# A change to a kernel

A Trainium2 kernel in Tile for eight cores. Each change is traced through the code before it is run; then its result is given, and at the end why.

## The inputs

From the reference program:

~~~python
D_MODEL = 1024
BATCH = 1
SEQ = 512
DEPTH = 2
D_MIX = D_MODEL
A_WIDTH = D_MIX // 2
B_WIDTH = D_MIX - A_WIDTH
A_HEADS = 4
A_HEAD_DIM = A_WIDTH // A_HEADS
CHUNK = 128
B_HEADS = 4
B_VAL_DIM = B_WIDTH // B_HEADS
B_KEY_DIM = B_VAL_DIM // 2
QK_WIDTH = B_HEADS * B_KEY_DIM
GATE_RANK = 16
GATE_NORMALIZER = 16.0
N_IN = 2 * A_WIDTH + 2 * QK_WIDTH + 2 * B_WIDTH + 2 * GATE_RANK
D_FF = 2816
CONV_WIDTH = 3
EPS = 1e-6
kernel_name = "hybrid_gmlp_gla_convffn_encoder"
_drawn_inputs = setup_float32
def setup_float32(seed: int = 0) -> dict:
    key = jax.random.key(0)
    ks = jax.random.split(key, 20)
    f32 = jnp.float32
    nrm = lambda k, shape, scale: jax.random.normal(k, shape, f32) * scale
    return {
        "x": nrm(ks[0], (BATCH, SEQ, D_MODEL), 1.0),
        "g_mix": 1.0 + nrm(ks[1], (DEPTH, D_MODEL), 0.02),
        "w_in": nrm(ks[2], (DEPTH, D_MODEL, N_IN), D_MODEL ** -0.5),
        "w_s": nrm(ks[3], (DEPTH, A_HEADS, CHUNK, CHUNK), CHUNK ** -0.5),
        "b_s": 1.0 + nrm(ks[4], (DEPTH, A_HEADS, CHUNK), 0.1),
        "ln_g": 1.0 + nrm(ks[5], (DEPTH, A_HEADS, A_HEAD_DIM), 0.02),
        "ln_b": nrm(ks[6], (DEPTH, A_HEADS, A_HEAD_DIM), 0.02),
        "w_gate_f": nrm(ks[7], (DEPTH, GATE_RANK, QK_WIDTH), GATE_RANK ** -0.5),
        "b_gate_f": nrm(ks[8], (DEPTH, QK_WIDTH), 0.1),
        "w_gate_b": nrm(ks[9], (DEPTH, GATE_RANK, QK_WIDTH), GATE_RANK ** -0.5),
        "b_gate_b": nrm(ks[10], (DEPTH, QK_WIDTH), 0.1),
        "g_gla": 1.0 + nrm(ks[11], (DEPTH, B_HEADS, B_VAL_DIM), 0.02),
        "w_out": nrm(ks[12], (DEPTH, D_MIX, D_MODEL), D_MIX ** -0.5),
        "g_ffn": 1.0 + nrm(ks[13], (DEPTH, D_MODEL), 0.02),
        "w_up": nrm(ks[14], (DEPTH, D_MODEL, 2 * D_FF), D_MODEL ** -0.5),
        "conv_w": nrm(ks[15], (DEPTH, CONV_WIDTH, 2 * D_FF), CONV_WIDTH ** -0.5),
        "conv_b": nrm(ks[16], (DEPTH, 2 * D_FF), 0.02),
        "w_down": nrm(ks[17], (DEPTH, D_FF, D_MODEL), D_FF ** -0.5),
        "g_final": 1.0 + nrm(ks[18], (D_MODEL,), 0.02),
    }
def setup_float32(seed=0):
    import zlib
    import numpy as np
    out = dict(_drawn_inputs(seed))
    spreads = {}
    factors = {'ln_g': 4.7,
     'ln_b': 4.745,
     'b_gate_f': 3.6,
     'b_gate_b': 3.343,
     'g_gla': 5.315,
     'g_ffn': 2.988,
     'conv_b': 3.093,
     'g_final': 2.906}
    for name, (base, spread) in spreads.items():
        noise = np.random.default_rng([zlib.crc32(name.encode()), seed]).standard_normal(out[name].shape)
        drawn = base * np.exp(spread * noise) if base else spread * noise
        out[name] = __import__('jax').numpy.asarray(drawn.astype(out[name].dtype))
    for name, factor in factors.items():
        out[name] = (out[name] * factor).astype(out[name].dtype)
    return out
def setup_inputs():
    return {k: jnp.asarray(v).astype(jnp.bfloat16) for k, v in setup_float32(0).items()}
~~~

## The kernel

This version passes the check below. Parts that the changes do not touch are left out, as marked.

~~~python
import ml_dtypes
import numpy as np
import concourse.bass as bass
from concourse import mybir
S = 512
HW_TILES = ((0, 128), (128, 128), (256, 96))
D_FF = 2816
EPS = 1e-6
ALL8 = ("core_a", "core_b", "hbm")
HEAD = ("core_a", "core_b")
LNEXP = "natural_log_exp_and_others"
GELU = "gelu_and_others"
def input_shard_spec():
    return {
# ... lines 15 to 17 left out
        "g_final": (ALL8,),
# ... lines 19 to 22 left out
        "ln_g": (None, HEAD, None),
        "ln_b": (None, HEAD, None),
# ... lines 25 to 30 left out
def _tables():
    bf = ml_dtypes.bfloat16
    ident = np.eye(128, dtype=np.float32).astype(bf)
# ... lines 34 to 37 left out
    masks = np.concatenate([mf, mf, mb, mb], axis=1).astype(bf)
# ... lines 39 to 51 left out
    return ident, masks, tab.reshape(2, 128, 30)
def kernel(tc, ins, outs):
    nc = tc.nc
    bf = mybir.dt.bfloat16
    f32 = mybir.dt.float32
    i32 = mybir.dt.int32
    A = mybir.ActivationFunctionType
    O = mybir.AluOpType
    out = outs[0]
    PE, ACT, DVE, POOL, SP = nc.tensor, nc.scalar, nc.vector, nc.gpsimd, nc.sync
# ... lines 62 to 65 left out
    pid_sp = nc.sync.partition_id()
    pid_v = nc.vector.partition_id()
    half_sp = pid_sp % 2
    head_sp = pid_sp // 2
# ... lines 70 to 75 stand in the diff
        cst = es.enter_context(tc.sbuf_pool(name="cst", bufs=1))
        big = es.enter_context(tc.sbuf_pool(name="big", bufs=1))
        wk = es.enter_context(tc.sbuf_pool(name="wk", bufs=2))
        wk1 = es.enter_context(tc.sbuf_pool(name="wk1", bufs=1))
        psp = es.enter_context(tc.psum_pool(name="psp", bufs=8))
        def ps(name, dt=f32):
            if dt == f32:
                return psp.tile([128, 512], f32, name=name, tag="ps")
            return psp.tile([128, 1024], dt, name=name, tag="ps")
        E = mybir.EngineType
        es.enter_context(
            tc.manual_schedule(engines={E.PE, E.Activation, E.DVE, E.SP, E.Pool})
        )
        ACT.preload_act_table_set(LNEXP)
        wz = cst.tile([128, 512], bf, name="wz")
        DVE.memset(wz[:], 0.0)
        def warm(n):
            p = ps("warm")
            for _ in range(n):
                PE.matmul(p[:], wz[:, 0:128], wz[:], start=True, stop=True)
        warm(6)
        xin = cst.tile([128, 4, 128], bf, name="xin")
        SP.dma_start(out=xin[:], in_=ins["x"][0].rearrange("(n p) c -> p n c", p=128))
        vga = cst.tile([2, 128], bf, name="vga")
        ACT.dma_start(out=vga[:], in_=ins["g_mix"][:, :])
        ident = cst.tile([128, 128], bf, name="ident")
        SP.dma_start(out=ident[:], in_=ident_d[:, :])
        wkr, wq2, wv, wva, wu, wg = [], [], [], [], [], []
        wgate, wo, wupg, wupv, wdn = [], [], [], [], []
        for l in range(2):
            wkr.append(big.tile([128, 8, 96], bf, name=f"wkr{l}"))
            wq2.append(big.tile([128, 8, 128], bf, name=f"wq2{l}"))
            wva.append(big.tile([128, 8, 128], bf, name=f"wva{l}"))
            wv.append(big.tile([128, 8, 128], bf, name=f"wv{l}"))
            wu.append(big.tile([128, 8, 128], bf, name=f"wu{l}"))
            wg.append(big.tile([128, 8, 128], bf, name=f"wg{l}"))
            wo.append(big.tile([128, 2, 4, 128], bf, name=f"wo{l}"))
            wupg.append(big.tile([128, 8, 352], bf, name=f"wupg{l}"))
# ... lines 114 to 129 stand in the diff
                POOL.tensor_copy(ap, src)
        def load_gate(l, eng):
            eng.dma_start(out=wgate[l][64:80, 0:64], in_=ins["w_gate_f"][l])
            eng.dma_start(out=wgate[l][80:96, 64:128], in_=ins["w_gate_b"][l])
            eng.dma_start(out=wgate[l][97:98, 0:64], in_=ins["b_gate_f"][l][None, :])
            eng.dma_start(out=wgate[l][97:98, 64:128], in_=ins["b_gate_b"][l][None, :])
        def load_kr(l, src=None):
            after(wkr[l][0:1, 0, 0:1], src)
            SP.dma_start(out=wkr[l][:, :, 64:96], in_=win[l][:, :, 2560:2592])
            SP.dma_start(out=wkr[l][:, :, 0:64], in_=win[l][:, :, bass.ds(head_sp * 64 + 1280, 64)])
        def load_seg(t, l, off, src=None):
            after(t[0:1, 0, 0:1], src)
            SP.dma_start(out=t[:], in_=win[l][:, :, bass.ds(head_sp * 128 + off, 128)])
        def load_u(l, src=None):
            load_seg(wu[l], l, 0, src)
        def load_va(l, src=None):
            load_seg(wva[l], l, 512, src)
        def load_q(l, src=None):
            after(wq2[l][0:1, 0, 0:1], src)
            SP.dma_start(out=wq2[l][:, :, 0:64], in_=win[l][:, :, bass.ds(head_sp * 64 + 1024, 64)])
        def load_v(l, src=None):
            load_seg(wv[l], l, 1536, src)
        def load_g(l, src=None):
            load_seg(wg[l], l, 2048, src)
        def load_wo(l, src=None):
            after(wo[l][0:1, 0, 0, 0:1], src)
            SP.dma_start(
                out=wo[l][:], in_=ins["w_out"][l].rearrange("(a h p) c -> p a h c", a=2, h=4)
            )
        def load_up(l, src=None):
            w = ins["w_up"][l].rearrange("(k p) c -> p k c", p=128)
            after(wupg[l][0:1, 0, 0:1], src)
            SP.dma_start(out=wupg[l][:], in_=w[:, :, bass.ds(pid_sp * 352, 352)])
            SP.dma_start(out=wupv[l][:], in_=w[:, :, bass.ds(pid_sp * 352 + D_FF, 352)])
        def load_dn(l, src=None):
            d = ins["w_down"][l].rearrange("(r q) c -> q r c", r=8)
            after(wdn[l][0:1, 0, 0, 0:1], src)
# ... lines 167 to 173 stand in the diff
        DVE.memset(ones_e[:], 1.0 / 128)
        eps = cst.tile([128, 1], f32, name="eps")
        DVE.memset(eps[:], EPS)
        c8 = cst.tile([8, 128], bf, name="c8")
        DVE.memset(c8[:], 1.0 / 1024)
        sgn = cst.tile([128, 2], f32, name="sgn")
# ... lines 180 to 191 left out
        shared = (
            [t[:] for t in xg_all[:2] + ss_all + mix_all] + [t[:] for t in hid_all] + [fss_all[:]]
        )
        NSEM = 4 * 4 + 2 * 2 + 2 * 4 + 4
# ... lines 196 to 201 stand in the diff
            sem_i[0] += 1
            inc = cc.remote_dma_broadcast_einops(dst, src, repeat=pattern, remote_sem=sem)
            cc.wait_inc(sem, inc, acquire=[acquire])
        def rsqrt(dst, src, tmp):
            ACT.activation(tmp, src, A.Ln, bias=eps[0 : src.shape[0], :])
            ACT.activation(dst, tmp, A.Exp, scale=-0.5)
        def send_x(i, add):
            ssrs = []
            sqs = []
            for hf in range(2):
                xg = wk.tile([128, 256], bf, name="xg")
                x_new = add(hf, xg)
                bcast(xg_all[i][:, hf], xg[:], "R p f -> S p R f", xg_all[i][:, hf])
                sq = wk.tile([128, 256], bf, name="sq")
                ACT.activation(sq[:], x_new[:], A.Square)
                sqs.append(sq)
            warm(2)
            for hf in range(2):
                pss = ps("pss")
                PE.matmul(pss[0:1, 0:256], ones[:, 0:1], sqs[hf][:], start=True, stop=True)
# ... lines 222 to 224 left out
                warm(1 if hf == 0 else 3)
            return xg
        def add_into(xT, pxs, g):
            xTg = [wk1.tile([128, 256], f32, name=f"xTg{hf}") for hf in range(2)]
            xn = [wk.tile([128, 256], f32, name=f"xT{hf}") for hf in range(2)]
            for hf in range(2):
                POOL.tensor_scalar(xTg[hf][:], xT[hf][:], g, None, O.mult)
            def add(hf, xg):
                DVE.scalar_tensor_tensor(xg[:], pxs[hf][:, 0:256], g, xTg[hf][:], O.mult, O.add)
                DVE.tensor_tensor(xn[hf][:], pxs[hf][:, 0:256], xT[hf][:], O.add)
                return xn[hf]
            return xn, add
        def recv_rstd(i, hf, rstd):
            prs = ps("prs")
            PE.matmul(prs[:, 0:256], c8[:], ss_all[i][:, hf], start=True, stop=True)
            rln = wk.tile([128, 256], f32, name="rln")
            rsqrt(rstd[:, hf], prs[:, 0:256], rln[:])
        px0 = ps("xT0", bf)
        for n in range(4):
            PE.transpose(px0[:, n * 128 : (n + 1) * 128], xin[:, n, :], ident[:])
        pga = ps("vgaT", bf)
        PE.transpose(pga[:, 0:2], vga[:], ident[0:2, 0:2])
        cga = cst.tile([128, 2], f32, name="cga")
        DVE.tensor_copy(cga[:], pga[:, 0:2])
        xT = [wk.tile([128, 256], f32, name=f"xT{hf}") for hf in range(2)]
        def first(hf, xg):
            src = px0[:, hf * 256 : hf * 256 + 256]
            DVE.tensor_scalar(xg[:], src, cga[:, 0:1], None, O.mult)
            DVE.tensor_copy(xT[hf][:], src)
# ... lines 254 to 264 stand in the diff
        SP.dma_start(
            out=tab[:],
            in_=tab_d[bass.ds(half_sp, 1), :, :].rearrange("o p (t k) -> (o p) t k", t=5),
        )
        ws_raw = cst.tile([128, 2, 128], bf, name="ws_raw")
# ... lines 270 to 282 stand in the diff
            SP.dma_start(
                out=cw[l * 4 : l * 4 + 3],
                in_=ins["conv_w"][l].rearrange("t (g c) -> t g c", g=2)[:, :, bass.ds(off, 352)],
            )
            SP.dma_start(
                out=cw[l * 4 + 3 : l * 4 + 4],
                in_=ins["conv_b"][l : l + 1].rearrange("t (g c) -> t g c", g=2)[:, :, bass.ds(off, 352)],
# ... lines 290 to 325 stand in the diff
            for gv in range(2):
                for j, (o, n) in enumerate(HW_TILES):
                    PE.transpose(
                        p[0:n, (gv * 3 + j) * 8 : (gv * 3 + j) * 8 + 8], cw[:, gv, o : o + n], ident[0:8, 0:8]
                    )
            for gv in range(2):
                for lo, hi, n in ((0, 2, 128), (2, 3, 96)):
                    DVE.tensor_scalar(
# ... lines 334 to 337 left out
                        O.mult,
                    )
            for lo, hi, n in ((0, 2, 128), (2, 3, 96)):
                DVE.tensor_scalar(cgh[0:n, lo:hi, :], cwT[0:n, 0, lo:hi, 3:8:4], 0.5, None, O.mult)
        def gate_diag(l):
            t = wk1.tile([128, 3, 3, 128], bf, name="dg")
            for j, (o, n) in enumerate(HW_TILES):
                DVE.tensor_tensor(
                    t[0:n, j],
                    ident[0:n, :].unsqueeze(1).broadcast_to([n, 3, 128]),
                    cwT[0:n, 0, j, 4 * l : 4 * l + 3].unsqueeze(2).broadcast_to([n, 3, 128]),
                    O.mult,
                )
            return t
        for l in range(2):
            xa = xg_all[2 * l]
            pkr = ps("p_kr")
            rstd = wk1.tile([128, 2, 256], bf, name="rstd")
            rln2 = wk1.tile([128, 512], f32, name="rln2")
            for hf in range(2):
                for k in range(8):
                    PE.matmul(
                        pkr[0:96, hf * 256 : hf * 256 + 256],
                        wkr[l][:, k, :],
                        xa[:, hf, k, :],
                        start=k == 0,
# ... lines 364 to 369 stand in the diff
                    )
                    rsqrt(rstd[:].rearrange("p a f -> p (a f)"), prs[:], rln2[:])
            hT = [big.tile([128, 8, 256], bf, name=f"hT{hf}", tag=f"h{hf}") for hf in range(2)]
            def scale_h(eng, hf, off):
                for r in range(0, 8, 4):
                    eng.tensor_tensor(
                        hT[hf][:, r : r + 4, :],
                        xa[:, bass.ds(off, 1), r : r + 4, :].rearrange("p o r f -> p (o r) f"),
                        rstd[:, bass.ds(off, 1), :].broadcast_to([128, 4, 256]),
                        O.mult,
                    )
            def proj(p, w, m, hf):
                for k in range(8):
# ... lines 383 to 389 stand in the diff
            em = wk1.tile([128, 4, 128], f32, name="em")
            ep = wk1.tile([128, 2, 128], f32, name="ep")
            kb = wk1.tile([64, 512], bf, name="kb")
            pu = ps("p_u")
            u = wk1.tile([128, 256], bf, name="u")
            va = wk1.tile([128, 2, 128], f32, name="va")
            th = wk1.tile([128, 256], f32, name="th")
            vb = wk1.tile([128, 4, 128], bf, name="vb")
            kinv = wk1.tile([128, 4, 128], bf, name="kinv")
            qdec = wk1.tile([128, 2, 128], bf, name="qdec")
            qc = wk1.tile([128, 2, 3, 128], bf, name="qc")
            def kr(dst, lo, n, off):
                DVE.tensor_tensor(
                    dst,
                    pkr[lo : lo + n].rearrange("p (a n i) -> p a n i", a=2, n=2)[:, bass.ds(off, 1)].rearrange(
                        "p o n i -> p (o n) i"
                    ),
                    rstd[lo : lo + n]
                    .rearrange("p a (n i) -> p a n i", n=2)[:, bass.ds(off, 1)]
                    .rearrange("p o n i -> p (o n) i"),
                    O.mult,
                )
            pzs = [None, None]
            def gate_z(c):
                pzs[c] = ps("p_z")
                z = pzs[c][:, 0:260].rearrange("p (n i) -> p n i", n=2)
                PE.matmul(z[0:64], wgate[l][64:98, 0:64], rT[64:98, 2 * c : 2 * c + 2, 1:131], start=True, stop=True)
                PE.matmul(z[64:128], wgate[l][64:98, 64:128], rT[64:98, 2 * c : 2 * c + 2, 0:130], start=True, stop=True)
                a = ab[:, 2 * c : 2 * c + 2, :]
                ACT.activation(a, z, A.Abs)
                ACT.activation(a, a, A.Exp, scale=-1.0)
                ACT.activation(a, a, A.Ln, bias=1.0)
                DVE.scalar_tensor_tensor(la[:, 2 * c : 2 * c + 2, :], z, 0.0, a, O.min, O.subtract)
                DVE.tensor_tensor_scan(
                    pre[:, 2 * c : 2 * c + 2, :].rearrange("p n i -> p (n i)"),
                    reset[:].rearrange("p n i -> p (n i)"),
                    la[:, 2 * c : 2 * c + 2, :].rearrange("p n i -> p (n i)"),
                    0.0,
# ... lines 428 to 434 stand in the diff
                        PE.matmul(
                            pv[:, n * 128 : (n + 1) * 128],
                            hT[half][:, k, (n % 2) * 128 : (n % 2) * 128 + 128],
                            wv[l][:, k, :],
# ... lines 439 to 444 stand in the diff
            scale_h(POOL, 1, oth_p)
            for c, off in ((0, half_v), (1, oth_v)):
# ... lines 447 to 452 stand in the diff
                    PE.matmul(
                        pva[:, n * 128 : (n + 1) * 128],
                        hT[0][:, k, n * 128 : n * 128 + 128],
                        wva[l][:, k, :],
# ... lines 457 to 473 stand in the diff
                    pk[:, c * 256 : c * 256 + 256].rearrange("p (n i) -> p n i", n=2),
# ... lines 475 to 481 stand in the diff
                tab[:, 0:4, :].rearrange("p t k -> p k t"),
# ... lines 483 to 496 stand in the diff
            for c in range(2):
                POOL.tensor_tensor(
                    qc[:, c],
                    qdec[:, c, :].unsqueeze(1).broadcast_to([128, 3, 128]),
# ... lines 501 to 513 stand in the diff
                    PE.matmul(
                        psc[:, c * 128 : (c + 1) * 128],
                        kinv[d * 64 : d * 64 + 64, c, :],
                        qdec[d * 64 : d * 64 + 64, c, :],
# ... lines 518 to 537 stand in the diff
                others = [m for m in range(4) if m != c]
                PE.matmul(o_, vb[:, c, :], sc[:, c, :], start=True, stop=False)
# ... lines 540 to 594 stand in the diff
            DVE.scalar_tensor_tensor(sg[:], po[:, 0:256], ghalf[:, l : l + 1], sg[:], O.mult, O.mult)
            DVE.tensor_tensor(mxb[:], ro[:], sg[:], O.mult)
            bcast(mix_all[l][:, :, 1, :], mxb[:], "R p f -> S p R f", mix_all[l][:, :, 1, :])
# ... lines 598 to 606 stand in the diff
                            pxs[s][:, 0:256],
                            wo[l][:, ab_, h, :],
                            mix_all[l][:, 2 * h + s, ab_, :],
                            start=ab_ == 0 and h == 0,
                            stop=ab_ == 1 and h == 3,
                        )
            xT, add = add_into(xT, pxs, col[:, l : l + 1])
            mark = send_x(2 * l + 1, add)
            if l == 0:
                load_dn(0, mark[0:1, 0:1])
                load_kr(1)
                load_u(1)
                load_gate(1, SP)
            xf = xg_all[2 * l + 1]
            rstd = wk1.tile([128, 2, 256], bf, name="rstd")
            pz0 = [ps("p_upg"), ps("p_upv")]
            def up0(hf, gv):
                for k in range(8):
                    PE.matmul(
                        pz0[gv][:, hf * 256 : hf * 256 + 256],
                        (wupg, wupv)[gv][l][:, k, 0:128],
                        xf[:, hf, k, :],
                        start=k == 0,
# ... lines 630 to 636 stand in the diff
            )
# ... lines 638 to 643 stand in the diff
            def scale_h2(eng, hf, r):
                eng.tensor_tensor(
                    h2[hf][:, r : r + 4, :],
                    xf[:, hf, r : r + 4, :],
                    rstd[:, hf : hf + 1, :].broadcast_to([128, 4, 256]),
                    O.mult,
                )
            rstd_f = rstd[:].rearrange("p a f -> p (a f)")
# ... lines 652 to 665 stand in the diff
                            pz[gv][0:n, hf * 256 : hf * 256 + 256],
                            (wupg, wupv)[gv][l][:, k, o : o + n],
                            h2[hf][:, k, :],
# ... lines 669 to 675 stand in the diff
                ACT.activation(z1[0:n, a:b], src[0:n, a:b], A.Identity, scale=c_[:, 1:2], bias=c_[:, 3:4])
                lo, hi = max(a, 1), min(b, 511)
                DVE.scalar_tensor_tensor(
                    z1[0:n, lo:b], src[0:n, lo - 1 : b - 1], c_[:, 0:1], z1[0:n, lo:b], O.mult, O.add
                )
                DVE.scalar_tensor_tensor(
                    z1[0:n, a:hi], src[0:n, a + 1 : hi + 1], c_[:, 2:3], z1[0:n, a:hi], O.mult, O.add
                )
            def gate_conv(j, zg, pc, a, b):
                n = HW_TILES[j][1]
                lo, hi = max(a, 1), min(b, 511)
                PE.matmul(pc[0:n, a:b], dg[0:n, j, 1, 0:n], zg[0:n, a:b], start=True, stop=False)
                PE.matmul(pc[0:n, lo:b], dg[0:n, j, 0, 0:n], zg[0:n, lo - 1 : b - 1], start=False, stop=False)
                PE.matmul(pc[0:n, a:hi], dg[0:n, j, 2, 0:n], zg[0:n, a + 1 : hi + 1], start=False, stop=True)
            def act(j, pc, z1, a, b):
                n = HW_TILES[j][1]
                th2 = wk.tile([128, 512], f32, name="th2")
                ACT.activation(
                    th2[0:n, a:b], pc[0:n, a:b], A.Tanh, scale=0.5, bias=cgh[0:n, j, l : l + 1]
                )
                DVE.scalar_tensor_tensor(
                    z1[0:n, a:b], pc[0:n, a:b], cwT[0:n, 0, j, 4 * l + 3 : 4 * l + 4], z1[0:n, a:b], O.add, O.mult
                )
                hid = wk.tile([128, 512], bf, name=f"hid{a}")
                DVE.scalar_tensor_tensor(hid[0:n, a:b], th2[0:n, a:b], 1.0, z1[0:n, a:b], O.add, O.mult)
                dst = hid_all[2][0:n, a // 256] if j == 2 else hid_all[j][0:n]
                bcast(dst, hid[0:n, a:b], "R p f -> S p R f", dst)
                return hid
            def new_z():
                return wk.tile([128, 512], f32, name="z1")
            def copy_g(j, pz):
                n = HW_TILES[j][1]
# ... lines 708 to 750 stand in the diff
                        PE.matmul(
                            pfs[hf][:, 0:256],
                            wdn[l][0:n, j, r, :],
                            rhs,
# ... lines 755 to 761 stand in the diff
                load_g(1)
                load_wo(1)
                load_up(1)
# ... lines 765 to 768 left out
        for hf in range(2):
            xg = wk.tile([128, 256], bf, name="xg")
            x_new = add(hf, xg)
            sq = wk.tile([128, 256], bf, name="sq")
            ACT.activation(sq[:], x_new[:], A.Square)
            p = ps("finT", bf)
            for n in range(2):
                PE.transpose(p[:, n * 128 : (n + 1) * 128], xg[:, n * 128 : (n + 1) * 128], ident[:])
# ... lines 777 to 779 left out
            pss = ps("pss")
            for n in range(2):
                PE.matmul(pss[:, n : n + 1], sq[:, n * 128 : (n + 1) * 128], ones[:, 0:1], start=True, stop=True)
            DVE.tensor_copy(fss[hf][:], pss[:, 0:2])
            bcast(fss_all[:, hf], fss[hf][:], "R p n -> S p R n", fss_all[:, hf])
        for hf in range(2):
            tot = wk.tile([128, 2], f32, name="tot")
            DVE.tensor_reduce(tot[:], fss_all[:, hf].rearrange("p r n -> p n r"), mybir.AxisListType.X, O.add)
            fr = wk.tile([128, 2], f32, name="fr")
            ACT.activation(fr[:], tot[:], A.Ln, bias=eps[:], scale=1.0 / 1024)
            ACT.activation(fr[:], fr[:], A.Exp, scale=-0.5)
            for q in range(2):
                n = 2 * hf + q
                ot = (wupg, wupv)[hf][0][:].rearrange("p k c -> p (k c)")[:, q * 1024 : q * 1024 + 1024]
                src = fin_all[:, n].rearrange("p r c -> p (r c)")
                DVE.tensor_scalar(ot, src, fr[:, q : q + 1], None, O.mult)
                SP.dma_start(out=out[0, n * 128 : (n + 1) * 128, :], in_=ot)
~~~

## The check

Each version is built for the chip and then run in the instruction-level simulator with its race detector on. The run must end, and the outputs must be finite and agree with the reference within bounds. A version can fail by a data race, a semaphore race, a deadlock, NaN or inf, wrong values, a read of memory that it has not written, or a refusal by the build. The simulator fills memory that was never written with NaN and refuses most reads of bytes that still belong to an earlier tile. Tile gives a tile its slot at its first write; tiles of one tag take their slots in the order in which the code first writes them, while other ready work may be reordered; a deadlock over slots is found when the kernel is built.

## Change 1, to the kernel above

~~~diff
--- before.py
+++ after.py
@@ -70,6 +70,8 @@
     half_v = nc.vector.snap(pid_v % 2)
     oth_v = nc.vector.snap(1 - pid_v % 2)
     oth_p = nc.gpsimd.snap(1 - nc.gpsimd.partition_id() % 2)
+    half_p = nc.gpsimd.snap(nc.gpsimd.partition_id() % 2)
+    half_t = nc.tensor.snap(nc.tensor.partition_id() % 2)
     from contextlib import ExitStack
     es = ExitStack()
     with es:
@@ -114,16 +116,9 @@
             wupv.append(big.tile([128, 8, 352], bf, name=f"wupv{l}"))
             wdn.append(big.tile([128, 3, 8, 128], bf, name=f"wdn{l}"))
             t = big.tile([128, 128], bf, name=f"wgate{l}")
-            POOL.memset(t[64:128, :], 0.0)
-            POOL.memset(t[96:97, :], 30000.0)
             wgate.append(t)
         rT = cst.tile([128, 4, 132], bf, name="rT")
-        POOL.memset(rT[64:128], 0.0)
-        POOL.memset(rT[96:98], 1.0)
-        POOL.memset(rT[96:97, :, 2:130], 0.0)
         reset = cst.tile([128, 2, 130], bf, name="reset")
-        POOL.memset(reset[:], 1.0)
-        POOL.memset(reset[:, :, 0:1], 0.0)
         win = [ins["w_in"][l].rearrange("(k p) c -> p k c", p=128) for l in range(2)]
         def after(ap, src):
             if src is not None:
@@ -167,7 +162,7 @@
             for j, (o, n) in enumerate(HW_TILES):
                 SP.dma_start(out=wdn[l][0:n, j], in_=d[o : o + n])
         load_kr(0)
-        load_gate(0, ACT)
+        load_q(0)
         ones = cst.tile([128, 128], bf, name="ones")
         DVE.memset(ones[:], 1.0)
         ones_e = cst.tile([128, 128], bf, name="ones_e")
@@ -196,6 +191,14 @@
         cc = es.enter_context(
             tc.collective(replica_groups=[list(range(8))], shared_outs=shared, sems=NSEM)
         )
+        for t in wgate:
+            POOL.memset(t[64:128, :], 0.0)
+            POOL.memset(t[96:97, :], 30000.0)
+        POOL.memset(rT[96:98], 1.0)
+        POOL.memset(rT[96:97, :, 2:130], 0.0)
+        POOL.memset(reset[:], 1.0)
+        POOL.memset(reset[:, :, 0:1], 0.0)
+        load_gate(0, ACT)
         sem_i = [0]
         def bcast(dst, src, pattern, acquire):
             sem = cc.sems[sem_i[0]]
@@ -254,11 +257,10 @@
             return xT[hf]
         mark = send_x(0, first)
         mk = mark[0:1, 0:1]
-        load_u(0, mk)
+        load_g(0, mk)
+        load_u(0)
         load_va(0)
-        load_q(0)
         load_v(0)
-        load_g(0)
         masks = cst.tile([128, 4, 128], bf, name="masks")
         SP.dma_start(out=masks[:], in_=masks_d[:, :].rearrange("p (a i) -> p a i", a=4))
         tab = cst.tile([128, 5, 6], f32, name="tab")
@@ -270,13 +272,15 @@
         SP.dma_start(out=ws_raw[:], in_=ins["w_s"][:, 0].rearrange("l i j -> i l j"))
         bs_row = cst.tile([1, 2, 128], bf, name="bs_row")
         SP.dma_start(out=bs_row[:], in_=ins["b_s"][:, 0, :].unsqueeze(0))
-        load_wo(0)
-        vec = cst.tile([9, 128], bf, name="vec")
+        lng = cst.tile([128, 2, 128], bf, name="lng")
+        SP.dma_start(out=lng[:], in_=ins["ln_g"][:, 0, :].unsqueeze(0).broadcast_to([128, 2, 128]))
+        lnb = cst.tile([128, 2, 128], bf, name="lnb")
+        SP.dma_start(out=lnb[:], in_=ins["ln_b"][:, 0, :].unsqueeze(0).broadcast_to([128, 2, 128]))
+        vec = cst.tile([5, 128], bf, name="vec")
         SP.dma_start(out=vec[0:2, :], in_=ins["g_ffn"][:, :])
         SP.dma_start(out=vec[2:4, :], in_=ins["g_gla"][:, 0, :])
-        SP.dma_start(out=vec[4:6, :], in_=ins["ln_g"][:, 0, :])
-        SP.dma_start(out=vec[6:8, :], in_=ins["ln_b"][:, 0, :])
-        SP.dma_start(out=vec[8:9, :], in_=ins["g_final"][None, :])
+        SP.dma_start(out=vec[4:5, :], in_=ins["g_final"][None, :])
+        load_wo(0)
         cw = cst.tile([8, 2, 352], bf, name="cw")
         off = pid_sp * 352
         for l in range(2):
@@ -290,36 +294,17 @@
             )
         load_up(0)
         wsT = cst.tile([128, 2, 128], bf, name="wsT")
-        ctab = cst.tile([128, 2, 128], f32, name="ctab")
         cwT = cst.tile([128, 2, 3, 8], f32, name="cwT")
-        col = cst.tile([128, 9], f32, name="col")
+        col = cst.tile([128, 5], f32, name="col")
         ghalf = cst.tile([128, 2], f32, name="ghalf")
         def setup_ws():
             p = ps("vecT", bf)
-            PE.transpose(p[:, 0:9], vec[:], ident[0:9, 0:9])
-            DVE.tensor_copy(col[:], p[:, 0:9])
+            PE.transpose(p[:, 0:5], vec[:], ident[0:5, 0:5])
+            for l in range(2):
+                PE.transpose(p[:, 128 + l * 128 : 256 + l * 128], ws_raw[:, l, :], ident[:])
+            DVE.tensor_copy(col[:], p[:, 0:5])
             DVE.tensor_scalar(ghalf[:], col[:, 2:4], 0.5, None, O.mult)
-            p = ps("wsT", bf)
-            for l in range(2):
-                PE.transpose(p[:, l * 128 : (l + 1) * 128], ws_raw[:, l, :], ident[:])
-            DVE.tensor_copy(wsT[:], p[:, 0:256].rearrange("p (l i) -> p l i", l=2))
-            pr = ps("rowsum")
-            PE.matmul(pr[:, 0:256], ones[:], wsT[:].rearrange("p l i -> p (l i)"), start=True, stop=True)
-            pb = ps("bsbc")
-            PE.matmul(
-                pb[:, 0:256], ones[0:1, :], bs_row[:].rearrange("p l i -> p (l i)"), start=True, stop=True
-            )
-            bsb = cst.tile([128, 2, 128], f32, name="bsb")
-            DVE.tensor_copy(bsb[:], pb[:, 0:256].rearrange("p (l i) -> p l i", l=2))
-            for l in range(2):
-                DVE.scalar_tensor_tensor(
-                    ctab[:, l, :],
-                    pr[:, l * 128 : (l + 1) * 128],
-                    col[:, 6 + l : 7 + l],
-                    bsb[:, l, :],
-                    O.mult,
-                    O.add,
-                )
+            DVE.tensor_copy(wsT[:], p[:, 128:384].rearrange("p (l i) -> p l i", l=2))
         cgh = cst.tile([128, 3, 2], f32, name="cgh")
         def setup_cw():
             p = ps("cwT", bf)
@@ -364,6 +349,7 @@
                         stop=k == 7,
                     )
                 if hf == 0:
+                    warm(2)
                     prs = ps("prs")
                     PE.matmul(
                         prs[:], c8[:], ss_all[2 * l][:].rearrange("p a f -> p (a f)"), start=True, stop=True
@@ -383,7 +369,7 @@
                     PE.matmul(
                         p[0:m, hf * 256 : hf * 256 + 256], w[:, k, :], hT[hf][:, k, :], start=k == 0, stop=k == 7
                     )
-            POOL.tensor_copy(wq2[l][:, :, 64:128], wq2[l][:, :, 0:64])
+            DVE.tensor_copy(wq2[l][:, :, 64:128], wq2[l][:, :, 0:64])
             la = wk1.tile([128, 4, 130], f32, name="la")
             ab = wk1.tile([128, 4, 130], f32, name="ab")
             pre = wk1.tile([128, 4, 130], f32, name="pre")
@@ -428,7 +414,16 @@
                     O.mult,
                     O.add,
                 )
-            pva, pq, pv, pk, pg = ps("p_va"), ps("p_q"), ps("p_v"), ps("p_k"), None
+            pva, pq, pv, pk, pg = ps("p_va"), ps("p_q"), ps("p_v"), ps("p_k"), ps("p_g")
+            def raw(p, w):
+                for k in range(8):
+                    PE.matmul(
+                        p[:, 0:256],
+                        w[:, k, :],
+                        xa[:, bass.ds(half_t, 1), k, :].rearrange("p o f -> p (o f)"),
+                        start=k == 0,
+                        stop=k == 7,
+                    )
             def values(half):
                 for n in range(2 * half, 2 * half + 2):
                     for k in range(8):
@@ -439,6 +434,7 @@
                             start=k == 0,
                             stop=k == 7,
                         )
+            raw(pq, wq2[l])
             kr(rT[64:96, 0:2, 2:130], 64, 32, half_v)
             kr(rT[64:96, 2:4, 2:130], 64, 32, oth_v)
             scale_h(DVE, 0, half_v)
@@ -447,6 +443,7 @@
                 kr(kb[:, c * 256 : c * 256 + 256].rearrange("p (n i) -> p n i", n=2), 0, 64, off)
             gate_z(0)
             gate_z(1)
+            raw(pg, wg[l])
             proj(pu, wu[l], 128, 0)
             for n in range(2):
                 for k in range(8):
@@ -457,17 +454,22 @@
                         start=k == 0,
                         stop=k == 7,
                     )
-            proj(pq, wq2[l], 128, 0)
             for d in range(2):
                 PE.matmul(pk[d * 64 : d * 64 + 64, :], ident[0:64, 0:64], kb[:], start=True, stop=True)
             values(0)
             values(1)
             ACT.activation(ep[:], pre[:, 0:2, 1:129], A.Exp, scale=sgn[:, 0:1])
+            epr = wk1.tile([128, 2, 128], f32, name="epr")
+            POOL.tensor_tensor(
+                epr[:].rearrange("p n i -> p (n i)"),
+                ep[:].rearrange("p n i -> p (n i)"),
+                rstd[:, bass.ds(half_p, 1), :].rearrange("p o f -> p (o f)"),
+                O.mult,
+            )
             for c in range(2):
                 ACT.activation(
                     em[:, 2 * c : 2 * c + 2], pre[:, 2 * c : 2 * c + 2, 1:129], A.Exp, scale=sgn[:, 1:2]
                 )
-            ACT.activation(vb[:, 0:2], pv[:, 0:256].rearrange("p (n e) -> p n e", n=2), A.Copy)
             def inv(c):
                 DVE.tensor_tensor(
                     kinv[:, 2 * c : 2 * c + 2],
@@ -475,7 +477,6 @@
                     em[:, 2 * c : 2 * c + 2],
                     O.mult,
                 )
-            inv(0)
             ct = wk1.tile([128, 6, 4], f32, name="ct")
             DVE.tensor_tensor(
                 ct[:],
@@ -483,14 +484,16 @@
                 pre[:, :, 129:130].rearrange("p n o -> p o n").broadcast_to([128, 6, 4]),
                 O.mult,
             )
+            inv(0)
             cx = wk1.tile([128, 6], f32, name="cx")
             DVE.tensor_reduce(cx[:], ct[:], mybir.AxisListType.X, O.add)
             ce = wk1.tile([128, 6], f32, name="ce")
             ACT.activation(ce[:], cx[:], A.Exp, scale=1.0 / 16)
+            ACT.activation(vb[:, 0:2], pv[:, 0:256].rearrange("p (n e) -> p n e", n=2), A.Copy)
             ACT.preload_act_table_set(GELU)
             inv(1)
             DVE.scalar_tensor_tensor(
-                qdec[:], pq[:, 0:256].rearrange("p (n i) -> p n i", n=2), 0.125, ep[:], O.mult, O.mult
+                qdec[:], pq[:, 0:256].rearrange("p (n i) -> p n i", n=2), 0.125, epr[:], O.mult, O.mult
             )
             cm = wk1.tile([128, 6], f32, name="cm")
             POOL.tensor_tensor(cm[:], ce[:], tab[:, 4, :], O.mult)
@@ -501,13 +504,17 @@
                     cm[:, 3 * c : 3 * c + 3].unsqueeze(2).broadcast_to([128, 3, 128]),
                     O.mult,
                 )
+            pgs = wk1.tile([128, 256], f32, name="pgs")
+            DVE.tensor_tensor(
+                pgs[:], pg[:, 0:256], rstd[:, bass.ds(half_v, 1), :].rearrange("p o f -> p (o f)"), O.mult
+            )
             pt = ps("p_kt", bf)
             for n in range(4):
                 PE.transpose(pt[:, n * 128 : (n + 1) * 128], kinv[:, n, :], ident[:])
             kt = wk1.tile([128, 4, 128], bf, name="kt")
+            DVE.tensor_copy(vb[:, 2:4], pv[:, 256:512].rearrange("p (n e) -> p n e", n=2))
             DVE.tensor_copy(kt[:], pt[:, 0:512].rearrange("p (n e) -> p n e", n=4))
-            DVE.tensor_copy(vb[:, 2:4], pv[:, 256:512].rearrange("p (n e) -> p n e", n=2))
-            sc = wk1.tile([128, 4, 128], bf, name="sc")
+            pscs = []
             for d in range(2):
                 psc = ps("p_s")
                 for c in range(2):
@@ -518,20 +525,60 @@
                         start=True,
                         stop=True,
                     )
-                DVE.tensor_tensor(
-                    sc[:, 2 * d : 2 * d + 2, :],
-                    psc[:, 0:256].rearrange("p (a i) -> p a i", a=2),
-                    masks[:, 2 * d : 2 * d + 2, :],
-                    O.mult,
-                )
+                pscs.append(psc)
             pd = ps("p_d")
             for n in range(4):
                 PE.matmul(pd[:, n * 128 : (n + 1) * 128], kt[:, n, :], vb[:, n, :], start=True, stop=True)
             ds = wk1.tile([128, 4, 128], bf, name="ds")
             ACT.activation(va[:], pva[:, 0:256].rearrange("p (n e) -> p n e", n=2), A.Gelu)
             ACT.activation(ds[:], pd[:].rearrange("p (n e) -> p n e", n=4), A.Copy)
-            pg = ps("p_g")
-            proj(pg, wg[l], 128, 0)
+            ACT.activation(th[:], pgs[:], A.Tanh, scale=0.5)
+            ACT.activation(u[:], pu[:, 0:256], A.Gelu)
+            ACT.preload_act_table_set(LNEXP)
+            if l == 0:
+                setup_ws()
+            st = wk1.tile([128, 2, 6], f32, name="st")
+            mv = wk1.tile([128, 2, 2], f32, name="mv")
+            var = wk1.tile([128, 2], f32, name="var")
+            rs = wk1.tile([128, 2], f32, name="rs")
+            nt = wk1.tile([128, 2], f32, name="nt")
+            sc = wk1.tile([128, 4, 128], bf, name="sc")
+            sg = wk1.tile([128, 256], f32, name="sg")
+            vc = wk1.tile([128, 2, 128], f32, name="vc")
+            vh = wk1.tile([128, 2, 128], bf, name="vh")
+            def mask(d):
+                DVE.tensor_tensor(
+                    sc[:, 2 * d : 2 * d + 2, :],
+                    pscs[d][:, 0:256].rearrange("p (a i) -> p a i", a=2),
+                    masks[:, 2 * d : 2 * d + 2, :],
+                    O.mult,
+                )
+            def center(n):
+                DVE.scalar_tensor_tensor(
+                    vc[:, n, :], va[:, n, :], mv[:, n, 0:1], lng[:, l, :], O.subtract, O.mult
+                )
+            mask(0)
+            for n in range(2):
+                DVE.bn_stats(st[:, n, :], va[:, n, :])
+            for n in range(2):
+                DVE.bn_aggr(mv[:, n, :], st[:, n, :])
+            mask(1)
+            DVE.tensor_scalar(var[:], mv[:, :, 1], EPS, None, O.add)
+            center(0)
+            DVE.tensor_scalar(rs[:].bitcast(i32), var[:].bitcast(i32), 1, None, O.arith_shift_right)
+            center(1)
+            DVE.tensor_scalar(
+                rs[:].bitcast(i32), rs[:].bitcast(i32), -1.0, float(0x5F3759DF), O.mult, O.add
+            )
+            for _ in range(2):
+                DVE.tensor_tensor(nt[:], rs[:], rs[:], O.mult)
+                DVE.scalar_tensor_tensor(nt[:], nt[:], -0.5, var[:], O.mult, O.mult)
+                DVE.scalar_tensor_tensor(rs[:], nt[:], 1.5, rs[:], O.add, O.mult)
+            for n in range(2):
+                DVE.scalar_tensor_tensor(
+                    vh[:, n, :], vc[:, n, :], rs[:, n : n + 1], lnb[:, l, :], O.mult, O.add
+                )
+            DVE.scalar_tensor_tensor(sg[:], th[:], 1.0, pgs[:], O.add, O.mult)
             po = ps("p_o")
             for c in range(2):
                 o_ = po[:, c * 128 : (c + 1) * 128]
@@ -540,55 +587,18 @@
                 PE.matmul(o_, vb[:, c, :], sc[:, 2 + c, :], start=False, stop=False)
                 for x, m in enumerate(others):
                     PE.matmul(o_, ds[:, m, :], qc[:, c, x, :], start=False, stop=x == 2)
-            ACT.activation(u[:], pu[:, 0:256], A.Gelu)
-            ACT.activation(th[:], pg[:, 0:256], A.Tanh, scale=0.5)
             so = wk1.tile([128, 256], bf, name="so")
             ACT.activation(so[:], po[:, 0:256], A.Square)
-            ACT.preload_act_table_set(LNEXP)
+            pm = ps("p_m")
+            for n in range(2):
+                o_ = pm[:, n * 128 : (n + 1) * 128]
+                PE.matmul(o_, ones[0:1, :], bs_row[:, l, :], start=True, stop=False)
+                PE.matmul(o_, vh[:, n, :], wsT[:, l, :], start=False, stop=True)
             pn = ps("p_n")
             PE.matmul(pn[:, 0:256], ones_e[:], so[:], start=True, stop=True)
-            st = wk1.tile([128, 2, 6], f32, name="st")
-            mv = wk1.tile([128, 2, 2], f32, name="mv")
-            for n in range(2):
-                DVE.bn_stats(st[:, n, :], va[:, n, :])
-            for n in range(2):
-                DVE.bn_aggr(mv[:, n, :], st[:, n, :])
-            var = wk1.tile([128, 2], f32, name="var")
-            DVE.tensor_scalar(var[:], mv[:, :, 1], EPS, None, O.add)
-            rs = wk1.tile([128, 2], f32, name="rs")
-            nt = wk1.tile([128, 2], f32, name="nt")
-            DVE.tensor_scalar(rs[:].bitcast(i32), var[:].bitcast(i32), 1, None, O.arith_shift_right)
-            DVE.tensor_scalar(
-                rs[:].bitcast(i32), rs[:].bitcast(i32), -1.0, float(0x5F3759DF), O.mult, O.add
-            )
-            for _ in range(2):
-                DVE.tensor_tensor(nt[:], rs[:], rs[:], O.mult)
-                DVE.scalar_tensor_tensor(nt[:], nt[:], -0.5, var[:], O.mult, O.mult)
-                DVE.scalar_tensor_tensor(rs[:], nt[:], 1.5, rs[:], O.add, O.mult)
-            vh = wk1.tile([128, 2, 128], bf, name="vh")
-            for n in range(2):
-                DVE.tensor_scalar(
-                    vh[:, n, :], va[:, n, :], mv[:, n, 0:1], rs[:, n : n + 1], O.subtract, O.mult
-                )
-            if l == 0:
-                setup_ws()
-            pm = ps("p_m")
-            for n in range(2):
-                PE.matmul(pm[:, n * 128 : (n + 1) * 128], vh[:, n, :], wsT[:, l, :], start=True, stop=True)
-            sg = wk1.tile([128, 256], f32, name="sg")
-            DVE.scalar_tensor_tensor(sg[:], th[:], 1.0, pg[:, 0:256], O.add, O.mult)
             mxa = wk1.tile([128, 256], bf, name="mxa")
             mxb = wk1.tile([128, 256], bf, name="mxb")
-            ma = wk1.tile([128, 2, 128], f32, name="ma")
-            DVE.scalar_tensor_tensor(
-                ma[:],
-                pm[:, 0:256].rearrange("p (n i) -> p n i", n=2),
-                col[:, 4 + l : 5 + l],
-                ctab[:, l, :].unsqueeze(1).broadcast_to([128, 2, 128]),
-                O.mult,
-                O.add,
-            )
-            DVE.tensor_tensor(mxa[:], ma[:].rearrange("p n i -> p (n i)"), u[:], O.mult)
+            DVE.tensor_tensor(mxa[:], pm[:, 0:256], u[:], O.mult)
             bcast(mix_all[l][:, :, 0, :], mxa[:], "R p f -> S p R f", mix_all[l][:, :, 0, :])
             ro = wk1.tile([128, 256], f32, name="ro")
             rsqrt(ro[:], pn[:, 0:256], ro[:])
@@ -598,9 +608,11 @@
             if l == 0:
                 setup_cw()
             dg = gate_diag(l)
-            warm(8)
+            warm(6)
             pxs = [ps("p_x0"), ps("p_x1")]
             for ab_ in range(2):
+                if ab_:
+                    warm(2)
                 for s in range(2):
                     for h in range(4):
                         PE.matmul(
@@ -630,7 +642,6 @@
                         stop=k == 7,
                     )
             up0(0, 1)
-            up0(0, 0)
             prs = ps("prs")
             PE.matmul(
                 prs[:], c8[:], ss_all[2 * l + 1][:].rearrange("p a f -> p (a f)"), start=True, stop=True
@@ -638,6 +649,7 @@
             rln2 = wk1.tile([128, 512], f32, name="rln2")
             rsqrt(rstd[:].rearrange("p a f -> p (a f)"), prs[:], rln2[:])
             ACT.preload_act_table_set(GELU)
+            up0(0, 0)
             up0(1, 1)
             up0(1, 0)
             h2 = [big.tile([128, 8, 256], bf, name=f"h2{hf}", tag=f"h{hf}") for hf in range(2)]
@@ -652,14 +664,13 @@
             scale_h2(DVE, 0, 0)
             scale_h2(DVE, 0, 4)
             scale_h2(POOL, 1, 4)
-            scale_h2(DVE, 1, 0)
             zr = wk1.tile([128, 512], f32, name="zr")
             DVE.tensor_tensor(zr[:], pz0[1][:], rstd_f, O.mult)
             zg0 = wk.tile([128, 512], bf, name="zg")
             DVE.tensor_tensor(zg0[:], pz0[0][:], rstd_f, O.mult)
-            def up(j, order):
+            scale_h2(DVE, 1, 0)
+            def up(j, pz, order):
                 o, n = HW_TILES[j]
-                pz = [ps("p_upg"), ps("p_upv")]
                 for gv, hf in order:
                     for k in range(8):
                         PE.matmul(
@@ -669,7 +680,6 @@
                             start=k == 0,
                             stop=k == 7,
                         )
-                return pz
             def val(j, src, a, b, z1):
                 n = HW_TILES[j][1]
                 c_ = cwT[0:n, 1, j, 4 * l : 4 * l + 4]
@@ -708,43 +718,37 @@
                 zg = wk.tile([128, 512], bf, name="zg")
                 ACT.activation(zg[0:n], pz[0][0:n], A.Copy)
                 return zg
-            pz1 = up(1, ((1, 0), (0, 0), (1, 1), (0, 1)))
+            pz1 = [ps("p_upg"), ps("p_upv")]
+            up(1, pz1, ((1, 0), (0, 0)))
             z1 = new_z()
             val(0, zr, 0, 512, z1)
             pc = ps("p_c")
             gate_conv(0, zg0, pc, 0, 512)
             act(0, pc, z1, 0, 512)
-            pz2 = up(2, ((1, 0), (1, 1)))
+            up(1, pz1, ((1, 1), (0, 1)))
             z1 = new_z()
             val(1, pz1[1], 0, 512, z1)
             zg1 = copy_g(1, pz1)
+            pz2 = [ps("p_upg"), ps("p_upv")]
+            up(2, pz2, ((1, 0), (1, 1)))
             pc = ps("p_c")
             gate_conv(1, zg1, pc, 0, 512)
-            for hf in range(2):
-                for k in range(8):
-                    PE.matmul(
-                        pz2[0][0:96, hf * 256 : hf * 256 + 256],
-                        wupg[l][:, k, 256:352],
-                        h2[hf][:, k, :],
-                        start=k == 0,
-                        stop=k == 7,
-                    )
+            up(2, pz2, ((0, 0), (0, 1)))
             act(1, pc, z1, 0, 512)
             z1 = new_z()
             val(2, pz2[1], 0, 512, z1)
             zg2 = copy_g(2, pz2)
-            pc = ps("p_c")
+            pcs = [ps("p_c"), ps("p_c")]
             for a in (0, 256):
-                gate_conv(2, zg2, pc, a, a + 256)
-                hid = act(2, pc, z1, a, a + 256)
+                gate_conv(2, zg2, pcs[a // 256], a, a + 256)
+            for a in (0, 256):
+                hid = act(2, pcs[a // 256], z1, a, a + 256)
             if l == 0:
                 load_q(1, hid[0:1, 511:512])
                 load_va(1)
             ACT.preload_act_table_set(LNEXP)
             pfs = [ps("p_f0"), ps("p_f1")]
             for j, (o, n) in enumerate(HW_TILES):
-                if j == 2:
-                    warm(3)
                 for hf in range(2):
                     for r in range(8):
                         rhs = hid_all[2][0:n, hf, r, :] if j == 2 else hid_all[j][0:n, r, hf * 256 : hf * 256 + 256]
@@ -755,7 +759,7 @@
                             start=j == 0 and r == 0,
                             stop=j == 2 and r == 7,
                         )
-            xT, add = add_into(xT, pfs, cga[:, 1:2] if l == 0 else col[:, 8:9])
+            xT, add = add_into(xT, pfs, cga[:, 1:2] if l == 0 else col[:, 4:5])
             if l == 0:
                 mark = send_x(2, add)
                 load_v(1, mark[0:1, 0:1])
~~~

### Trace

1. The diff, in order.
   - New registers `half_p` (Pool) and `half_t` (PE).
   - The memsets of `wgate`, `rT` and `reset` leave the start. They return after `tc.collective`, followed by `load_gate(0, ACT)`. `POOL.memset(rT[64:128], 0.0)` has no counterpart there.
   - `load_q(0)` runs early, and the loads of `wg`, `wu` and `wo` change order.
   - `lng` and `lnb` [128,2,128] arrive by broadcast DMA. `vec` shrinks from 9 rows to 5, and `col` to 5 columns.
   - `setup_ws` uses one PSUM tile; `ctab`, the row sum and the bias broadcast go.
   - `warm(2)` comes before `prs`. The `wq2` duplication moves to DVE.
   - `raw` computes q and g from unscaled `xa`. `epr` and `pgs` apply `rstd`.
   - `inv(0)`, the `vb` copies, the masks (`pscs`), the Gelu/Tanh calls and the layer-norm block are reordered. `pm` accumulates the bias.
   - The warm counts change. `up0(0, 0)` and `scale_h2(DVE, 1, 0)` move. `up` takes `pz`, `pcs` holds two tiles, and `g_final` is read at `col[:, 4:5]`.

2. Registers. Does an engine use another engine's register? `half_t` is used only in `PE.matmul` of `raw`, `half_p` only in `POOL.tensor_tensor` for `epr`, and `half_v` in the DVE op for `pgs`. Each matches its engine. The Pool op has only SBUF operands (`ep`, `rstd`, `epr`), so the Trainium skill's page "PSUM — Partial Sum Buffer", which bars GpSimd from PSUM, is respected.

3. `wgate`. `POOL.memset(t[64:128, :], 0.0)` and then row 96 = 30000 precede `load_gate(0, ACT)`, which fills rows 64:80, 80:96 and 97. The matmul reads rows 64:98. Rows 64:98 are all written, with Tile tracking the overlaps. For layer 1, `load_gate(1, SP)` comes much later. Closed. `reset` gets 1.0 everywhere and then 0 in column 0, as before.

4. `rT`, shape [128,4,132]: who writes rows 64:96 now?
   - Writers left: `POOL.memset(rT[96:98], 1.0)` covers rows 96 and 97. `POOL.memset(rT[96:97, :, 2:130], 0.0)` covers row 96. `kr(rT[64:96, 0:2, 2:130], ...)` and `kr(rT[64:96, 2:4, 2:130], ...)` cover rows 64:96, columns 2 to 129 only.
   - Readers in `gate_z`: `rT[64:98, 2 * c : 2 * c + 2, 1:131]` reads columns 1 to 130. `rT[64:98, 2 * c : 2 * c + 2, 0:130]` reads columns 0 to 129.
   - For c=0, chunks 0 and 1: columns 1 and 130 of rows 64:96 are read by the first matmul, and columns 0 and 1 by the second. For c=1 the same holds for chunks 2 and 3. No printed line writes those columns. In the passing version `POOL.memset(rT[64:128], 0.0)` did.

5. Could a left-out line supply them? Lines 180 to 191 lie between `sgn` and `shared` and are unseen. They were present while the deleted memset did this work, so nothing indicates a second write there. `rT` is in `cst`, whose `bufs=1`, under its own name, so no earlier tile fills its bytes.

6. Do the values matter?
   - Row 96 holds weight 30000 and `rT` = 1 at columns 0, 1 and 130, so padding gives a large z and `la` = 0 there. That relied on rows 64:96 being zero, or at least finite.
   - With the simulator's fill, if the read were let through, the products of weights in rows 64:96 with NaN would make z NaN at the padding.
   - `la` is then NaN at index 0 of each chunk. The scan starts with `reset` = 0 there, and 0 times the state plus NaN is NaN. `pre` is poisoned, and so are `ep`, `em`, `ct` and all later mixing.
   - The first offending instruction is the first matmul of `gate_z(0)` in layer 0, on every core.

7. Is there a build failure that comes earlier? A deadlock over `ps` slots would be found at build. Taking the first-write order in a layer with eight slots:
   - If the slots are dealt in turn: `pkr` 0, warm 1, `prs` 2, `pq` 3, z 4 and 5, `pg` 6, `pu` 7, `pva` 0, `pk` 1, `pv` 2.
   - Dealt so, `pva` needs `pkr` free. Its last readers are the `kb` calls of `kr`, issued on DVE ahead of `gate_z`, so they do not wait on `pva`.
   - Dealt so, `p_kt` 3 needs `qdec`, `p_s` 4 and 5 need the `la` reads, and `p_d` 6 needs `pgs`; all precede on DVE.
   - In layer 0, dealt so, `vecT` 7 needs the Gelu of `pu`. On ACT that follows `ds` and `th`, which need `p_d` and `pgs`, both earlier. Dealt so, `p_o` 0 needs the Gelu of `pva`, `p_m` 1 needs `inv(1)`, and `p_n` 2 needs the `vb` copies. No cycle.

8. Slots in the feed-forward part.
   - `up(1, pz1, ((1, 0), (0, 0)))` first writes `pz1[1]` and then `pz1[0]`, then `pc` of tile 0, then `pz2[1]`, `pc` of tile 1, `pz2[0]` and the two `pcs`.
   - Taking `pz0[1]`, `prs`, `pz0[0]` as 5, 6, 7, these become 0, 1, 2, 3, 4, 5, 6, 7. Slot 5 needs `zr`, 6 needs `rsqrt`, 7 needs `zg0`, all issued earlier.
   - `pfs` takes 0 and 1, freed by `val(1, ...)` and `copy_g(1, ...)`. No cycle.

9. PSUM accumulation in `pm`: can the second `start=True` spoil the first half? The PSUM page says that a first matmul clears the bits of the whole bank over its quadrants, not the data. For n=0 both matmuls finish before n=1 starts, since the code issues them in that order and the tensor-engine page keeps matmuls in program order. The finished columns keep their data. Closed. `pcs` puts each half in its own tile.

10. Layer-norm algebra. `vc` = (va − mean)·`lng`, `vh` = `vc`·`rs` + `lnb`, and then `pm` = bias + `vh`ᵀ·`wsT`. The old form was gain·(normalised product) + `ln_b`·rowsum + bias. They agree up to rounding. `ones[0:1, :]` and `bs_row` are both on partition 0.

11. q and g. `raw` omits `rstd`, which is per token; `epr` and `pgs` multiply by it along the free axis. `rstd` is written before `epr` and `pgs`. `wq2` columns 64:128 are copied by DVE before `raw(pq, wq2[l])`. `col[:, 4:5]` holds `g_final`, in row 4 of `vec`. These close.

12. Weighing. The certain fault is the missing zeroing of `rT[64:96]`, columns 0, 1 and 130, met in `gate_z(0)` of layer 0 on any schedule. It is a read of never-written bytes, and NaN in the outputs would only be its consequence. No build-time fault was found ahead of it. The version is expected to fail on the unwritten read, with a NaN report as the alternative form of the same fault.

Verdict before the run: it reads memory that it has not written, or goes out of bounds (chance of passing: 4 in 100).

### Result

The version read memory that it had not written, or went out of bounds.

~~~text
concourse.bass_interp.WorkerFailure: Worker process crashed during simulation: 4 (exit code 1), 5 (exit code 1), 7 (exit code 1), 8 (exit code 1)
Worker 4 raised RuntimeError: Attempt to read data for sbuf tensor rT_159 (id: 32) accessed memory that's partially uninitialized
(The other workers' errors are in this exception's `raised`, and on stderr.)
~~~

## Trying a fix

Step 4 found this fault: the message's `rT_159` is `rT`, whose rows 64:96 in columns 0, 1 and 130 lost their only printed writer when `POOL.memset(rT[64:128], 0.0)` went. The four crashed workers, 4, 5, 7 and 8, fit step 12's fault on every core. The repair zeroes the tile before its ones.

~~~diff
--- before.py
+++ after.py
@@ -195,4 +195,5 @@
             POOL.memset(t[64:128, :], 0.0)
             POOL.memset(t[96:97, :], 30000.0)
+        POOL.memset(rT[64:128], 0.0)
         POOL.memset(rT[96:98], 1.0)
         POOL.memset(rT[96:97, :, 2:130], 0.0)
~~~

The memset writes rows 64:128 whole before the ones and before the `kr` writes, so both matmuls of `gate_z` read written bytes in both layers, and the padding columns are finite again. It stays behind `tc.collective`, where the change put the setup. It takes no new space, semaphore or slot. The remaining risk is a second fault that this stop hid: a slot cycle was ruled out at build, but the reordered sends, `raw` and layer norm ran little or not at all. Chance of passing: 88 in 100.

The patched version passed the check.

The run confirms that one zeroing of `rT[64:128]` ahead of the ones closes the fault and that no second fault stops the check; the patched version was not run on a chip. It cures the fault. The try is wrong to speak of "reordered sends": the printed `bcast` calls keep their order among themselves. The patch gives up one deletion of the change, while the memset stays in the block after `tc.collective`. Its old place before `tc.collective` would also supply the zeros.

## Why change 1 failed

The deciding rule, a matmul's read of its operands needs a prior write, is the check's. Before the change the deleted whole-block memset protected the padding columns, whose rows 64:96 are meant to be zero.

On a chip the matmul would take leftover bytes. Moderate values vanish beside the 30000 from row 96; NaN or huge ones would poison the scan. Harm is therefore unclear and not run.

The trace in hindsight. The forecast was right. Step 4 decided it.

Step 9 is false in "For n=0 both matmuls finish before n=1 starts": the Trainium skill's tensor-engine page has one matmul's drain overlap the next one's fill. What holds is that they start and complete in program order, so PSUM writes land in issue order; its conclusion stands.

Step 6 is too weak in "or at least finite": a finite value whose product outweighs the 30000 would also break `la` = 0 at the padding.

Step 5 guessed about the left-out lines 180 to 191; the message and the repair settle that they leave at least part of those columns unwritten. Step 8 rested on assumed slots 5, 6, 7. The patched version passes with only the one memset added, which settles the slot, accumulation and algebra doubts of steps 7 to 11 as far as the simulator goes.

To carry over. When a change moves a block of initialising memsets, subtract the remaining writers' ranges from the ranges that readers take, padding columns included; a whole-tile memset may be the only writer of the edges.
